# A change to a kernel

A Trainium2 kernel in raw Bass. Each change is traced through the code before it is run; then its result is given, and at the end why.

## The inputs

From the reference program:

~~~python
D_MODEL = 1024
BATCH = 1
SEQ = 256
DEPTH = 2
PLE_DIM = 256
EPS = 1e-6
N_ATTN_HEADS = 8
N_BUCKETS = 32
MAX_DISTANCE = 128
SC_WIDTH = D_MODEL // 2
CONV_WIDTH = 3
SWA_HEADS = N_ATTN_HEADS
SWA_KV_HEADS = 2
SWA_HEAD_DIM = (D_MODEL // 2) // SWA_HEADS
SWA_WINDOW = 128
SWA_BLOCK = 128
SWA_Q_WIDTH = SWA_HEADS * SWA_HEAD_DIM
SWA_KV_WIDTH = SWA_KV_HEADS * SWA_HEAD_DIM
D_IN_EVEN = 3 * SC_WIDTH + SWA_Q_WIDTH + 2 * SWA_KV_WIDTH
MOBA_HEADS = N_ATTN_HEADS
MOBA_HEAD_DIM = D_MODEL // MOBA_HEADS
MOBA_BLOCK = 256
MOBA_TOPK = 3
MOBA_Q_CHUNK = 32
D_FF = ((8 * D_MODEL // 3 + 127) // 128) * 128
N_EXPERTS = 8
TOP_K = 2
D_FF_EXPERT = 7 * D_MODEL // 2
N_EVEN = (DEPTH + 1) // 2
N_ODD = DEPTH // 2
kernel_name = "hybrid_conv_swa_moba_moe_trunk"
_drawn_inputs = setup_inputs
def setup_inputs(seed: int = 0) -> dict:
    key = jax.random.key(seed)
    ks = iter(jax.random.split(key, 40))
    f32 = jnp.float32
    def dense(shape, fan_in):
        return jax.random.normal(next(ks), shape, f32) * (fan_in ** -0.5)
    def gain(shape):
        return 1.0 + 0.05 * jax.random.normal(next(ks), shape, f32)
    return {
        "x": jax.random.normal(next(ks), (BATCH, SEQ, D_MODEL), f32),
        "p": jax.random.normal(next(ks), (DEPTH, BATCH, SEQ, PLE_DIM), f32),
        "rel_bias": 0.5 * jax.random.normal(next(ks), (N_BUCKETS, N_ATTN_HEADS), f32),
        "final_norm": gain((D_MODEL,)),
        "e_norm_mix": gain((N_EVEN, D_MODEL)),
        "e_w_in": dense((N_EVEN, D_MODEL, D_IN_EVEN), D_MODEL),
        "e_conv_w": dense((N_EVEN, CONV_WIDTH, SC_WIDTH), CONV_WIDTH),
        "e_sinks": 0.5 * jax.random.normal(next(ks), (N_EVEN, SWA_HEADS), f32),
        "e_w_out": dense((N_EVEN, SC_WIDTH + SWA_Q_WIDTH, D_MODEL), SC_WIDTH + SWA_Q_WIDTH),
        "e_norm_ffn": gain((N_EVEN, D_MODEL)),
        "e_ffn_gate": dense((N_EVEN, D_MODEL, D_FF), D_MODEL),
        "e_ffn_up": dense((N_EVEN, D_MODEL, D_FF), D_MODEL),
        "e_ffn_down": dense((N_EVEN, D_FF, D_MODEL), D_FF),
        "e_norm_ple": gain((N_EVEN, D_MODEL)),
        "e_ple_gate": dense((N_EVEN, D_MODEL, D_MODEL), D_MODEL),
        "e_ple_proj": dense((N_EVEN, PLE_DIM, D_MODEL), PLE_DIM),
        "o_norm_mix": gain((N_ODD, D_MODEL)),
        "o_w_qkv": dense((N_ODD, D_MODEL, 3 * D_MODEL), D_MODEL),
        "o_w_o": dense((N_ODD, D_MODEL, D_MODEL), D_MODEL),
        "o_norm_ffn": gain((N_ODD, D_MODEL)),
        "o_router": dense((N_ODD, D_MODEL, N_EXPERTS), D_MODEL),
        "o_exp_gate": dense((N_ODD, N_EXPERTS, D_MODEL, D_FF_EXPERT), D_MODEL),
        "o_exp_up": dense((N_ODD, N_EXPERTS, D_MODEL, D_FF_EXPERT), D_MODEL),
        "o_exp_down": dense((N_ODD, N_EXPERTS, D_FF_EXPERT, D_MODEL), D_FF_EXPERT),
        "o_norm_ple": gain((N_ODD, D_MODEL)),
        "o_ple_gate": dense((N_ODD, D_MODEL, D_MODEL), D_MODEL),
        "o_ple_proj": dense((N_ODD, PLE_DIM, D_MODEL), PLE_DIM),
    }
def setup_inputs(seed=0):
    import zlib
    import numpy as np
    out = dict(_drawn_inputs(seed))
    spreads = {}
    factors = {'e_sinks': 4.742, 'o_norm_ple': 66.872, 'e_norm_ple': 3.262, 'o_norm_mix': 2.96}
    for name, (base, spread) in spreads.items():
        noise = np.random.default_rng([zlib.crc32(name.encode()), seed]).standard_normal(out[name].shape)
        drawn = base * np.exp(spread * noise) if base else spread * noise
        out[name] = jnp.asarray(drawn.astype(out[name].dtype))
    for name, factor in factors.items():
        out[name] = (out[name] * factor).astype(out[name].dtype)
    return out
~~~

## The kernel

This version passes the check below. Parts that the changes do not touch are left out, as marked.

~~~python
from contextlib import ExitStack
import numpy as np
import concourse.bass as bass
from concourse import mybir
F32 = mybir.dt.float32
F32R = mybir.dt.float32r
I32 = mybir.dt.int32
U32 = mybir.dt.uint32
ALU = mybir.AluOpType
ACT = mybir.ActivationFunctionType
AX = mybir.AxisListType.X
P = 128
SEQ, D, HEADS, BUCKETS, PLE = 256, 1024, 8, 32, 256
TT = SEQ // P
KC = D // P
# ... lines 16 to 25 left out
EXPERTS, TOP_K, D_FFE = 8, 2, 3584
CUT = 7 * P
# ... lines 28 to 30 left out
DUOS = EXPERTS // 2
EXTRA = 4
MOST = DUOS + EXTRA
SMALL = P // 2
OTHERS = EXPERTS - 1
WIDE_RANKS = DUOS - 1
SMALL_ROWS = MOST * P
ROWS = SMALL_ROWS + MOST * SMALL
LAST_AT = 2 * MOST
TILE = 2048
RAW, HI, LO = 6, 4, 3
# ... lines 42 to 47 left out
PROJ1_T = OUT1_T + 4
# ... lines 49 to 60 left out
assert all(CYCLE % n == 0 for n in (RAW, HI, LO)) and STEP_TILES % len(RING) == 0 and STEP_WIDE % CYCLE == 0
assert all((MOE_T + i) % RAW == RING[i] for i in range(RAW))
C_IDENT, C_TRI, C_IOTA, C_ONES = 0, P, 2 * P, 3 * P
# ... lines 64 to 72 stand in the diff
    c[:, C_TRI:C_TRI + P] = np.arange(P)[:, None] < np.arange(P)[None]
    c[:, C_IOTA:C_IOTA + P] = np.arange(P)
    c[:, C_ONES:C_ONES + P] = 1.0
# ... lines 76 to 83 stand in the diff
    bucket = np.where(dist < exact, dist, np.minimum(far, BUCKETS - 1))
    oh = np.zeros((BUCKETS + 1, 2, DIAGS), np.float32)
# ... lines 86 to 91 left out
def trunk(nc, x, p, rel_bias, final_norm, e_norm_mix, e_w_in, e_conv_w, e_sinks, e_w_out,
          e_norm_ffn, e_ffn_gate, e_ffn_up, e_ffn_down, e_norm_ple, e_ple_gate, e_ple_proj,
          o_norm_mix, o_w_qkv, o_w_o, o_norm_ffn, o_router, o_exp_gate, o_exp_up, o_exp_down,
          o_norm_ple, o_ple_gate, o_ple_proj, consts, onehots, out):
# ... lines 96 to 103 stand in the diff
            return ctx.enter_context(nc.sbuf_tensor(name, shape, dt))
        def sem(name):
            return ctx.enter_context(nc.semaphore(name))
# ... lines 107 to 110 left out
        xn = sb("xn", [P, TT, D])
# ... lines 112 to 128 left out
        cst = sb("cst", [P, C_END])
# ... lines 130 to 139 left out
        work = sb("work", [P, 6 * D])
# ... lines 141 to 155 left out
        conv_a = work[:, 3712:4224].rearrange("p (j t) -> p j t", j=2)
        q1T = work[:, 0:2 * D].rearrange("p (j t) -> p j t", j=HEADS)
        k1T = work[:, 2 * D:4 * D].rearrange("p (j t) -> p j t", j=HEADS)
# ... lines 159 to 171 stand in the diff
        x_small = scores.rearrange("p b n -> p (b n)")[:, 0:KC * SMALL].rearrange("p (k t) -> p k t", k=KC)
        hidT_s = scores.rearrange("p b n -> p (b n)")[:, KC * SMALL:KC * SMALL + CUT].rearrange("p (q t) -> p q t", q=PARTS)
# ... lines 174 to 177 left out
        route = work[:, 4 * D:5 * D]
        logitT = work[0:2 * EXPERTS, 5 * D:5 * D + SEQ]
        ffn_silu = work[:, 0:D].rearrange("p (t n) -> p t n", t=TT)
# ... lines 181 to 193 stand in the diff
        iota = cst[:, C_IOTA:C_IOTA + P]
        E = EXPERTS
        R = lambda a, n: route[:, a:a + n]
# ... lines 197 to 206 left out
        before = cst[:, C_BEFORE:C_EIDX].rearrange("p (e f) -> p e f", e=E)
        eidx = cst[:, C_EIDX:C_STACK]
        count, over, orank, erank, room = R(116, 8), R(124, 8), R(132, 8), R(140, 8), R(148, 8)
        O = OTHERS
        more = R(288, O * O).rearrange("p (e f) -> p e f", e=O)
        same = R(340, O * O).rearrange("p (e f) -> p e f", e=O)
        by_rank = R(392, O * O).rearrange("p (r e) -> p r e", r=O)
        rank_ids = R(444, O * O).rearrange("p (r e) -> p r e", r=O)
# ... lines 215 to 227 stand in the diff
        picked = R(832, 32).rearrange("p (k t e) -> p k t e", k=TOP_K, t=TT)
        base, lift, rows = R(864, 8), R(872, 8), R(880, 4).rearrange("p (k t) -> p k t", k=TOP_K)
        gated = R(888, 32).rearrange("p (k t e) -> p k t e", k=TOP_K, t=TT)
# ... lines 231 to 233 left out
        bank = [banks[i // 2][:, i % 2 * HALF:(i % 2 + 1) * HALF] for i in range(8)]
# ... lines 235 to 245 left out
        rrow_ready, rrow_made, rows_scaled = sem("rrow_ready"), sem("rrow_made"), sem("rows_scaled")
# ... lines 247 to 269 left out
        chosen_ready, ranks_ready, jobs_ready = sem("chosen_ready"), sem("ranks_ready"), sem("jobs_ready")
        pick_made, gather_ready, xg_hi_made, xg_lo_made = sem("pick_made"), sem("gather_ready"), sem("xg_hi_made"), sem("xg_lo_made")
        job_read = sem("job_read")
        pickT_ready, place_made = sem("pickT_ready"), sem("place_made")
        e_silu_made, e_hid_made = sem("e_silu_made"), sem("e_hid_made")
        hidT_ready, hidT_hi_made, hidT_lo_made = sem("hidT_ready"), sem("hidT_hi_made"), sem("hidT_lo_made")
# ... lines 276 to 287 stand in the diff
        h_weighted, early_out, late_out = sem("h_weighted"), sem("early_out"), sem("late_out")
# ... lines 289 to 291 left out
        def last_duo(eng):
            eng.wait_ge(count_ready, 1)
# ... lines 294 to 342 left out
        def _(sp):
            def load(n, src):
                if n >= RAW:
                    sp.wait_ge(lo_made, n - RAW + 1)
# ... lines 347 to 354 left out
            for t in range(TT):
                sp.dma_start(h[:, t], x[0, t * P:(t + 1) * P, :]).then_inc(x_loaded[t], 16)
# ... lines 357 to 394 left out
            def slot_free(i, j, b):
                was = i - len(RING)
                if j is None and was < SKIP:
                    if i - SKIP < RAW:
                        sp.wait_ge(lo_made, MOE_T - RAW + (i - SKIP) + 1)
                    elif i - SKIP == RAW:
                        sp.wait_ge(logitT_ready, 1)
                    else:
                        sp.wait_ge(tile_used, MOE_T)
# ... lines 404 to 406 left out
                if was in wide_tiles(j):
                    sp.wait_ge(lo_made, wide_no(wide_tiles(j).index(was), j, b) + 1)
                else:
                    sp.wait_ge(tile_used, tile_at(was, j, b) + 1)
# ... lines 411 to 430 left out
            def wide_of(j):
                return sp.value_load(job_int[0:1, bass.ds(j, 1)], min_val=0, max_val=EXPERTS - 1)
# ... lines 433 to 441 stand in the diff
            first_small = sp.value_load(job_int[0:1, MOST:MOST + 1], min_val=0, max_val=EXPERTS - 1)
# ... lines 443 to 450 left out
            def pair(j):
                wide, small = wide_of(j), small_of(j)
                superstep(wide, 1, small, 0, small, j, 1)
                sp.wait_ge(jobs_ready, 1)
# ... lines 455 to 465 left out
            for i in range(4):
                sp.wait_ge(tile_used, tile_at(STEP_TILES + i, last, 1) + 1)
                place_tile(RING[i], rows_of(o_ple_gate[0], i))
            for b in range(4):
                t, half = b // 2, b % 2
                cols = slice(half * HALF, (half + 1) * HALF)
                sp.wait_ge(late_out if t else early_out, half + 1)
                sp.dma_start(out[0, t * P:(t + 1) * P, cols], xn[:, t, cols]).then_inc(out_stored, 16)
            sp.wait_ge(out_stored, 16 * 4)
        @block.gpsimd
        def _(pool):
# ... lines 477 to 487 left out
            pool.dma_start(sink[:, :], bass.AP(tensor=e_sinks.tensor, offset=0, ap=[[0, P], [1, HEADS]])).then_inc(aux_loaded, 16)
# ... lines 489 to 495 left out
            def link(ins):
                ins.then_inc(pool_step, 1)
                steps[0] += 1
                pool.wait_ge(pool_step, steps[0])
            def sum_experts(*pairs):
                for n in (4, 2, 1):
                    for src, dst in pairs:
                        lead = (slice(None),) * (len(src.shape) - 1)
                        to = src[lead + (slice(0, n),)] if n > 1 else dst
                        ins = pool.tensor_tensor(to, src[lead + (slice(0, n),)], src[lead + (slice(n, 2 * n),)], ALU.add)
                    link(ins)
            def rank_experts():
# ... lines 508 to 520 stand in the diff
                        ins = pool.tensor_tensor(terms[:, q, t], of_slot, of[:, t].unsqueeze(1).broadcast_to((P, slots, E)), ALU.mult)
# ... lines 522 to 534 stand in the diff
                link(pool.tensor_tensor(spill, pos1, room.unsqueeze(1).broadcast_to((P, TT, E)), ALU.subtract))
                pool.tensor_scalar(spill, spill, 0.5, None, ALU.is_gt)
                for k in range(TOP_K):
# ... lines 538 to 552 left out
                link(ins)
                for k in range(TOP_K):
# ... lines 555 to 587 stand in the diff
                pool.wait_ge(y_rows_stored, 1)
                for k in range(TOP_K):
# ... lines 590 to 593 left out
                pool.wait_ge(rows_added, 1)
            def load_gain(i):
                pool.dma_start(gain, bass.AP(tensor=gains[i].tensor, offset=gains[i].offset, ap=[[0, P], [1, D]]))\
# ... lines 597 to 607 stand in the diff
        def _(act):
            act.dma_start(oh, onehots).then_inc(diag_in_loaded, 16)
            act.dma_start(rel[0:BUCKETS, :], rel_bias).then_inc(diag_in_loaded, 16)
            act.dma_start(rel[BUCKETS:BUCKETS + 1, :], consts[0:1, C_ONES:C_ONES + HEADS]).then_inc(diag_in_loaded, 16)
            act.dma_start(cst[:, :], consts).then_inc(cst_loaded, 16)
            def split(n, at=None, rounds=None, size=TILE):
                at = n if at is None else at
                rounds = n // RAW if rounds is None else rounds
                act.wait_ge(tile_loaded[at % RAW], 16 * rounds + 16)
                act.activation(w_hi[:, at % HI, 0:size], raw[:, at % RAW, 0:size], ACT.Copy).then_inc(hi_made, 1)
# ... lines 618 to 802 left out
            def last_square(k, b, cols, to):
                act.wait_ge(h_ready, 4 * 5 + k)
                at = slice(b % 2 * HALF + cols.start, b % 2 * HALF + cols.stop)
                act.activation(xn[:, b // 2, at], h[:, b // 2, at], ACT.Square, scale=(2 * D) ** -0.5,
                               accum_out=ssq[:, to, b // 2:b // 2 + 1]).then_inc(squares_made, 1)
            def early_half(half):
# ... lines 809 to 811 left out
                act.activation(xn[:, 0, cols], hg[:, 0, cols], ACT.Copy, scale=rstd[:, 0:1]).then_inc(early_out, 1)
# ... lines 813 to 831 left out
            act.wait_ge(zero_rows_made, 1)
            act.dma_start(y_dram[(DUOS - 1) * P:MOST * P, :].rearrange("(j p) d -> p j d", p=P),
                          zero_rows.unsqueeze(1).broadcast_to((P, EXTRA + 1, D))).then_inc(y_stored, 16)
            act.dma_start(y_dram[SMALL_ROWS + (DUOS - 1) * SMALL:, :].rearrange("(j p) d -> p j d", p=SMALL),
                          zero_rows[0:SMALL].unsqueeze(1).broadcast_to((SMALL, EXTRA + 1, D))).then_inc(y_stored, 16)
# ... lines 837 to 842 left out
            split(PLE0_T + 4 + HI)
# ... lines 844 to 850 stand in the diff
                    act.activation(q1T[:, 2 * pair:2 * pair + 2], bank[i % 4][:, :].rearrange("p (j t) -> p j t", j=2),
# ... lines 852 to 869 left out
            act.activation(logitT, bank[0][0:2 * EXPERTS, 0:SEQ], ACT.Copy).then_inc(logitT_made, 1)
            act.wait_ge(rstd_made, 5)
            for t in range(TT):
                act.activation(xn[:, t], h[:, t], ACT.Copy, scale=rstd[:, t:t + 1]).then_inc(rows_scaled, 1)
# ... lines 874 to 879 left out
            def projected(b):
                act.wait_ge(*((tile_used, PROJ1_T + 1) if b == 3 else (proj_ready, b + 1)))
                act.activation(proj1[:, b], bank[b][:, :], ACT.Copy).then_inc(proj_made, 1)
            def gathered(half, j=None):
                act.wait_ge(gather_ready, half + 1 if j is None else 3 * j + (half + 1))
                src = bank[half + (4 if j is None else 0)]
                for k in range(4 * half, 4 * half + 4):
                    ins = act.activation(xw_hi[:, k], src[:, k % 4 * P:(k % 4 + 1) * P], ACT.Copy,
                                         scale=gainT[:, k, 4:5])
                ins.then_inc(xg_hi_made, 1)
            def gathered_small(j=None):
                act.wait_ge(gather_ready, 3 if j is None else 3 * j + 3)
# ... lines 892 to 903 left out
            def next_wide(w, j, b):
                used(wide_tiles(j)[w - HI], j, b)
                split_wide(w, j, b)
# ... lines 907 to 938 left out
            def step_of(b, j, first=False, final=False):
                next_wide(4, j, b)
                if first:
                    y_wide(j, tile_at(47, j, 1))
                    act.wait_ge(y_made, 2 * j + 2)
                    act.dma_start(y_dram[bass.ds(j * P, P), :], y_sb).then_inc(y_stored, 16)
# ... lines 945 to 952 left out
                if first:
                    act.wait_ge(s_y_made, 2 * j + 2)
                    for half in range(2):
                        act.dma_start(y_dram[bass.ds(j * SMALL + SMALL_ROWS, SMALL), half * HALF:(half + 1) * HALF],
                                      y_s[half * SMALL:(half + 1) * SMALL]).then_inc(y_stored, 16)
                for w in range(9, 16):
                    next_wide(w, j, b)
                second_part(j, b, turn_next=b == 1 and not final, placing=final)
                if final:
                    return
# ... lines 963 to 969 stand in the diff
                used(15, None, None)
# ... lines 971 to 977 left out
                for w in range(18, 24):
# ... lines 979 to 988 stand in the diff
                step_of(1, j)
# ... lines 990 to 1010 left out
        def _(pe):
# ... lines 1012 to 1318 left out
            def gate(i, n, at):
# ... lines 1320 to 1325 left out
                hi, lo = w_tile(at, D)
# ... lines 1327 to 1386 left out
            logits(range(KC), x_lo, x_lo_made).then_inc(logitT_ready, 1)
# ... lines 1388 to 1394 stand in the diff
                w = w_tile(PROJ1_T, D)
# ... lines 1396 to 1405 left out
            pe.matmul(bank[5][:, 8:16], tri, chosen[1], start=True, stop=False)
# ... lines 1407 to 1416 stand in the diff
                    if c % 4 == 3:
                        mm.then_inc(gather_ready, 1)
            def gather_small():
                pe.wait_ge(pick_made, 2 * TT)
                for c in range(KC):
                    for t in range(TT):
# ... lines 1423 to 1437 stand in the diff
                for half, t in QUARTERS:
# ... lines 1439 to 1464 left out
            def wide_up(first, k, i, j, b, rows=None):
                w = wide_tiles(j).index(i)
                hi, lo = wide_tile(w, CUT // 2)
# ... lines 1468 to 1485 left out
                product(xw_hi, lo, stop=k == KC - 1).then_inc(tile_used, 1)
# ... lines 1487 to 1515 left out
            def small_down(k, i, j, b):
# ... lines 1517 to 1520 left out
                for kk in range(chunks):
                    for half in range(2):
                        mm = pe.matmul(bank[4][half * SMALL:(half + 1) * SMALL, :], hidT_s[:, 2 * (k % 4) + kk, rows],
                                       w[:, kk, half * HALF:(half + 1) * HALF], start=(k, kk) == (0, 0), stop=(k, kk) == (7, chunks - 1),
# ... lines 1525 to 1531 stand in the diff
                mm.then_inc(pickT_ready, 1)
            def second_part(j, b, start, stop, turn_next=False, final=False):
# ... lines 1534 to 1546 left out
                for k in range(KC):
                    small_up(k, 36 + k, j, b)
# ... lines 1549 to 1555 stand in the diff
                    if final and k == 6:
                        turn_hid(s + 1)
                    wide_down(k, 40 + k, j, b, start, stop)
            def step_of(b, j, first=False, final=False):
# ... lines 1560 to 1563 left out
                for k in range(KC):
                    if k == 2:
                        turn_hid(s)
# ... lines 1567 to 1577 stand in the diff
                pe.wait_ge(s_y_made, s)
                if first:
                    pe.wait_ge(xg_hi_made, 3 * j + 6)
# ... lines 1581 to 1590 stand in the diff
            for i in range(16, 32):
# ... lines 1592 to 1617 left out
        def _(ve):
            steps = [0]
            def link(ins):
                ins.then_inc(vec_step, 1)
                steps[0] += 1
                ve.wait_ge(vec_step, steps[0])
            def split(n, at=None, size=TILE):
                at = n if at is None else at
                if at is not n or n >= LO:
                    ve.wait_ge(tile_used, n - LO + 1)
                ve.wait_ge(hi_made, n + 1)
                ve.tensor_tensor(w_lo[:, at % LO, 0:size], raw[:, at % RAW, 0:size], w_hi[:, at % HI, 0:size], ALU.subtract)\
                    .then_inc(lo_made, 1)
# ... lines 1631 to 1645 left out
            def rstd_diag():
                for t in range(TT):
                    ve.tensor_scalar(rdiag[:, t * P:(t + 1) * P], ident, rstd[:, t:t + 1], None, ALU.mult).then_inc(rdiag_made, 1)
            def lows(i, halves=(0, 1), pairs=(0, 1)):
                for k in [4 * half + c for half in halves for c in range(2 * pairs[0], 2 * pairs[-1] + 2)]:
                    ve.wait_ge(x_hi_made, KC * i + k // 2 * 2 + 2)
                    if i == 4:
                        if k % 2 == 0:
                            ve.tensor_tensor(x_lo[:, k:k + 2, :], bank[TURN_BANKS[i][k // 2]][:, :].rearrange("p (k t) -> p k t", k=2),
                                             x_hi[:, k:k + 2, :], ALU.subtract).then_inc(x_lo_made, 2)
                        continue
                    src = bank[TURN_BANKS[i][k // 2]][:, (k % 2) * SEQ:(k % 2 + 1) * SEQ]
                    ve.scalar_tensor_tensor(out=x_lo[:, k, :], in0=src, scalar=gainT[:, k, i:i + 1], in1=x_hi[:, k, :],
                                            op0=ALU.mult, op1=ALU.subtract).then_inc(x_lo_made, 1)
# ... lines 1660 to 1674 left out
            def last_embed():
                parts = ((0, 0, HALF), (1, 0, HALF), (2, 0, HALF), (3, 0, HALF // 2), (3, HALF // 2, HALF))
                for k, (b, start, stop) in enumerate(parts):
# ... lines 1678 to 1683 left out
                    ve.tensor_tensor(h[:, t, at], h[:, t, at], sig[:, b, start:stop], ALU.add).then_inc(h_ready, 1)
# ... lines 1685 to 1692 left out
            def add_banks(first, done, n, quarters=QUARTERS):
                for half, t in quarters:
                    wait_sum(ve, done, 2 * t + half, n)
                    at, src = h[:, t, half * HALF:(half + 1) * HALF], bank[first + 2 * t + half][:, :]
                    ve.tensor_tensor(at, at, src, ALU.add).then_inc(h_ready, 1)
            def attention(layer, scale, lead, extra, early=lambda hd: None):
# ... lines 1699 to 1718 left out
                def output(hd):
                    ve.wait_ge(oT_hi_made, first + hd + 1)
                    dst, src = head_out(layer, hd, m_lo)
                    ve.tensor_tensor(dst, src, head_out(layer, hd, m_hi)[0], ALU.subtract).then_inc(oT_lo_made, 1)
# ... lines 1723 to 1877 left out
            def embed():
                for q, (half, t) in enumerate(QUARTERS):
# ... lines 1880 to 1884 left out
                    ve.tensor_tensor(at, at, sig[:, b], ALU.add).then_inc(h_ready, 1)
# ... lines 1886 to 1898 left out
            def scale_k(i):
                pair, part = i // 3, i % 3
                if part == 0:
# ... lines 1902 to 1904 left out
                    ve.tensor_tensor(k1T[:, 2 * pair:2 * pair + 2], bank[i % 4][:, :].rearrange("p (j t) -> p j t", j=2),
                                     rrow[:, :].unsqueeze(1).broadcast_to((P, 2, SEQ)), ALU.mult).then_inc(k1_made, 1)
# ... lines 1907 to 1930 left out
            ve.tensor_tensor(tmp2, tmp2, before.unsqueeze(1).broadcast_to((P, TT, E, E)), ALU.mult).then_inc(tied, 1)
# ... lines 1932 to 1935 left out
            ve.tensor_scalar(chosen, rank, TOP_K - 0.5, None, ALU.is_lt).then_inc(chosen_ready, 1)
# ... lines 1937 to 1945 left out
            for t in range(TT):
                ve.tensor_scalar(pick[:, t], iota, pos1[:, t, 0:1], -1.0, ALU.subtract, ALU.is_equal).then_inc(pick_made, 1)
            def rank_counts():
                ve.memset(job_int[:, :], 0)
                link(ve.memset(erank[:, 0:1], -1.0))
                mine = count[:, 1:].unsqueeze(2).broadcast_to((P, O, O))
                other = count[:, 1:].unsqueeze(1).broadcast_to((P, O, O))
                ve.tensor_tensor(more, other, mine, ALU.is_gt)
                link(ve.tensor_tensor(same, other, mine, ALU.is_equal))
                link(ve.tensor_tensor(same, same, before[:, 1:, 1:], ALU.mult))
                link(ve.tensor_tensor(more, more, same, ALU.add))
# ... lines 1957 to 1962 left out
            def name_experts():
# ... lines 1964 to 1966 left out
                ve.tensor_copy(job_int[:, MOST:MOST + DUOS], ids[0:1, WIDE_RANKS:]).then_inc(ids_ready, 1)
                for t in range(TT):
                    ve.tensor_scalar(pick_s[:, t], iota[:, 0:SMALL], small_pos[:, t:t + 1], -1.0, ALU.subtract, ALU.is_equal)                        .then_inc(pick_made, 1)
            def count_pairs():
# ... lines 1971 to 1974 left out
                ve.tensor_scalar(job_int[:, LAST_AT:LAST_AT + 1], extras[0:1], float(DUOS - 1), None, ALU.add).then_inc(count_ready, 1)
            def share_routes():
                ve.wait_ge(gates_made, 1)
# ... lines 1978 to 1991 stand in the diff
                for k in range(4 * half, 4 * half + 4):
                    ins = ve.scalar_tensor_tensor(out=xw_lo[:, k], in0=src[:, k % 4 * P:(k % 4 + 1) * P],
                                                  scalar=gainT[:, k, 4:5], in1=xw_hi[:, k], op0=ALU.mult, op1=ALU.subtract)
                ins.then_inc(xg_lo_made, 1)
            def scattered(quarters):
                for half, t in quarters:
                    ve.wait_ge(scatter_ready, QUARTERS.index((half, t)) + 1)
                    at = h[:, t, half * HALF:(half + 1) * HALF]
                    ve.tensor_tensor(at, at, scatter_bank[half, t], ALU.add).then_inc(h_ready, 1)
            def add_rows(t, k):
                if (t, k) == (0, 0):
                    ve.wait_ge(y_gathered, 16 * TOP_K * TT)
                link(ve.scalar_tensor_tensor(out=h[:, t], in0=y_of[k][t], scalar=gate_of[:, k, t:t + 1], in1=h[:, t],
                                             op0=ALU.mult, op1=ALU.add))
            def lo(w, j=None, b=None):
                back, size = w - LO, wide_size(w % STEP_WIDE)
                i = wide_tiles(j)[w] if w < STEP_WIDE else STEP_TILES + WIDE_AT[w - STEP_WIDE]
                if back < 0 and j is None:
                    ve.wait_ge(tile_used, wide_no(back) + 1)
                elif back < 0:
                    ve.wait_ge(tile_used, tile_at(STEP_TILES + back, j, b + (-1)) + 1)
                else:
                    ve.wait_ge(tile_used, tile_at(wide_tiles(j)[back], j, b) + 1)
                ve.wait_ge(hi_made, wide_no(w, j, b) + 1)
                ve.tensor_tensor(w_lo[:, (MOE_T + w) % LO, 0:size], ring[RING[i % len(RING)]][:, 0:size],
                                 w_hi[:, (MOE_T + w) % HI, 0:size], ALU.subtract).then_inc(lo_made, 1)
# ... lines 2018 to 2023 left out
            def low_wide(g, j, b):
                ve.wait_ge(hidT_hi_made, 2 * steps_done(j, b) + (g + 1))
                at = slice(g * PARTS, (g + 1) * PARTS)
                ve.tensor_tensor(hidT_lo[:, at], turned(2 * g if j is None else g), hidT_hi[:, at], ALU.subtract).then_inc(hidT_lo_made, 1)
# ... lines 2028 to 2032 left out
            def small_sums(used_no, keep=None):
# ... lines 2034 to 2037 left out
                else:
                    ve.tensor_tensor(y_s, y_s, bank[4], ALU.add).then_inc(s_y_made, 1)
            def second_part(j, b, turn_next=False, adding=False):
# ... lines 2041 to 2050 left out
                if adding:
                    for k in range(TOP_K):
                        add_rows(1, k)
                    ve.sem_inc(rows_added, 1)
# ... lines 2055 to 2058 left out
            def step_of(b, j, first=False, final=False):
                for w in range(LO, 8):
                    lo(w, j, b)
                if final:
                    for k in range(TOP_K):
# ... lines 2064 to 2070 stand in the diff
                    return
# ... lines 2072 to 2085 stand in the diff
            count_pairs()
# ... lines 2087 to 2089 left out
            for w in range(11, 16):
                lo(w)
# ... lines 2092 to 2097 stand in the diff
            last = last_duo(ve)
# ... lines 2099 to 2105 stand in the diff
            nj = last + 1
# ... lines 2107 to 2139 left out
~~~

## The check

Each version is built for the chip and then run in the instruction-level simulator with its race detector on. The run must end, and the outputs must be finite and agree with the reference within bounds. A version can fail by a data race, a semaphore race, a deadlock, NaN or inf, wrong values, a read of memory that it has not written, or a refusal by the build. The simulator fills memory that was never written with NaN and refuses most reads of bytes that still belong to an earlier tile.

## Change 1, to the kernel above

~~~diff
--- before.py
+++ after.py
@@ -64,9 +64,7 @@
 C_BEFORE = 4 * P
 C_EIDX = C_BEFORE + EXPERTS * EXPERTS
 C_STACK = C_EIDX + EXPERTS
-C_TOKEN = C_STACK + EXPERTS
-ID = 16
-C_END = C_TOKEN + SEQ // P * ID
+C_END = C_STACK + EXPERTS
 def shape_constants():
     c = np.zeros((P, C_END), np.float32)
     c[:, C_IDENT:C_IDENT + P] = np.eye(P)
@@ -76,8 +74,7 @@
     e = np.arange(EXPERTS)
     c[:, C_BEFORE:C_EIDX] = (e[None] < e[:, None]).reshape(-1)
     c[:, C_EIDX:C_STACK] = e
-    c[:, C_TOKEN:C_END] = np.arange(P)[:, None] + np.repeat(np.arange(0, SEQ, P), ID)[None]
-    c[0:2 * EXPERTS, C_STACK:C_TOKEN] = np.concatenate([np.eye(EXPERTS)] * 2)
+    c[0:2 * EXPERTS, C_STACK:C_END] = np.concatenate([np.eye(EXPERTS)] * 2)
     dist = np.arange(DIAGS) - (P - 1)
     exact = BUCKETS // 2
     far = exact + (np.log(np.maximum(dist, exact) / exact) / np.log(P / exact) * (BUCKETS - exact)).astype(int)
@@ -96,8 +93,6 @@
     gains = [e_norm_mix[0:1], e_norm_ffn[0:1], e_norm_ple[0:1], o_norm_mix[0:1], o_norm_ffn[0:1],
              o_norm_ple[0:1], final_norm.rearrange("(a d) -> a d", a=1)]
     diag_dram = nc.dram_tensor("diag_scratch", (HEADS, 2 * DIAGS), F32, kind="Internal").ap()
-    xn_dram = nc.dram_tensor("xn_scratch", (SEQ, D), F32, kind="Internal").ap()
-    ids_dram = nc.dram_tensor("ids_scratch", (ROWS, ID), U32, kind="Internal").ap()
     y_dram = nc.dram_tensor("y_scratch", (ROWS, D), F32, kind="Internal").ap()
     with ExitStack() as ctx:
         def sb(name, shape, dt=F32):
@@ -159,13 +154,14 @@
         v1 = work[:, 4 * D:6 * D].rearrange("p (t n) -> p t n", t=TT)
         hid = work[:, 0:UP]
         sig = work[:, 2 * D:4 * D].rearrange("p (b n) -> p b n", b=4)
-        xg_sb = work[:, 4 * D:5 * D]
         zero_rows = work[:, 4 * D:5 * D]
         y_of = [[xn[:, 0], xn[:, 1]], [bias.rearrange("p h m -> p (h m)")[:, 2 * D:3 * D], work[:, 4 * D:5 * D]]]
         y_sb = work[:, 2 * D:3 * D]
         y_s = work[:, 3 * D:3 * D + HALF]
         pick = work[:, 3 * D:3 * D + 2 * P].rearrange("p (t s) -> p t s", t=TT)
         pick_s = work[:, 3 * D + 2 * P:3 * D + 3 * P].rearrange("p (t s) -> p t s", t=TT)
+        next_pick = work[:, 4 * D:4 * D + 2 * P].rearrange("p (t s) -> p t s", t=TT)
+        next_pick_s = work[:, 4 * D + 2 * P:4 * D + 3 * P].rearrange("p (t s) -> p t s", t=TT)
         pick_g = work[:, 2 * D:2 * D + 4 * P].rearrange("p (q t s) -> p q t s", q=2, t=TT)
         place = work[:, 3 * D + 4 * P:4 * D]
         hid_s = work[:, 5 * D:5 * D + CUT]
@@ -181,13 +177,10 @@
         ffn_hid = work[:, D:2 * D].rearrange("p (t n) -> p t n", t=TT)
         ffn_hi = [m_hi[:, 4 * i:4 * i + 4] for i in range(2)]
         ffn_lo = [m_lo[:, 4 * i:4 * i + 4] for i in range(2)]
-        jobs = sb("jobs", [P, EXTRA + 1, 2, 2, TT])
+        jobs = sb("jobs", [P, MOST, 2, 2, TT])
         job = sb("job", [P, 1, 2, 2, TT])
         job_int = sb("job_int", [1, LAST_AT + 1], I32)
         row_of = sb("row_of", [P, TOP_K, TT], U32)
-        token = sb("token", [P, TT, ID], U32)
-        wide_ids = sb("wide_ids", [P, ID], U32)
-        small_ids = sb("small_ids", [SMALL, ID], U32)
         gate_of = sb("gate_of", [P, TOP_K, TT])
         table_probe = sb("table_probe", [1, 5])
         ident = cst[:, C_IDENT:C_IDENT + P]
@@ -215,13 +208,13 @@
         ids, extras = R(496, O), R(504, 1)
         small_terms = R(506, TT * O).rearrange("p (t e) -> p t e", t=TT)
         small_pos = R(520, TT)
-        slots = EXTRA + 2
-        of_slot = R(528, slots * E).rearrange("p (o e) -> p o e", o=slots)
-        terms = R(576, 4 * slots * E).rearrange("p (q t o e) -> p q t o e", q=2, t=TT, o=slots)
-        room_terms = R(160, slots * E).rearrange("p (o e) -> p o e", o=slots)
+        slots = 2 * DUOS + EXTRA
+        of_slot = R(576, slots * E).rearrange("p (o e) -> p o e", o=slots)
+        terms = work[:, 3584:3584 + 4 * slots * E].rearrange("p (q t o e) -> p q t o e", q=2, t=TT, o=slots)
+        room_terms = R(672, slots * E).rearrange("p (o e) -> p o e", o=slots)
         id_terms = R(208, EXTRA * E).rearrange("p (o e) -> p o e", o=EXTRA)
-        sums = R(240, 4 * slots).rearrange("p (q t o) -> p q t o", q=2, t=TT)
-        slot_room, extra_ids = R(264, slots), R(272, EXTRA)
+        sums = R(288, 4 * slots).rearrange("p (q t o) -> p q t o", q=2, t=TT)
+        slot_room, extra_ids = R(240, slots), R(272, EXTRA)
         spill = R(768, 16).rearrange("p (t e) -> p t e", t=TT)
         home = R(784, 16).rearrange("p (t e) -> p t e", t=TT)
         mine = R(800, 32).rearrange("p (k t e) -> p k t e", k=TOP_K, t=TT)
@@ -276,12 +269,10 @@
         y_made, scatter_ready = sem("y_made"), sem("scatter_ready")
         s_silu_made, s_hid_made = sem("s_silu_made"), sem("s_hid_made")
         s_turned, s_hidT_made, s_y_made = sem("s_turned"), sem("s_hidT_made"), sem("s_y_made")
-        rows_added = sem("rows_added")
+        rows_added, place_ready = sem("rows_added"), sem("place_ready")
         ids_ready = sem("ids_ready")
-        zero_rows_made, ids_zeroed, rows_made = sem("zero_rows_made"), sem("ids_zeroed"), sem("rows_made")
-        ranked, pool_step, count_ready, xg_free = sem("ranked"), sem("pool_step"), sem("count_ready"), sem("xg_free")
-        ids_scattered, xg_loaded = sem("ids_scattered"), sem("xg_loaded")
-        token_made, xn_stored, ids_loaded = sem("token_made"), sem("xn_stored"), sem("ids_loaded")
+        zero_rows_made, rows_made = sem("zero_rows_made"), sem("rows_made")
+        ranked, pool_step, count_ready = sem("ranked"), sem("pool_step"), sem("count_ready")
         y_stored, y_rows_stored, y_gathered = sem("y_stored"), sem("y_rows_stored"), sem("y_gathered")
         out_stored = sem("out_stored")
         sum_ready = sem("sum_ready")
@@ -433,9 +424,6 @@
             def small_of(j):
                 return sp.value_load(job_int[0:1, bass.ds(j + MOST, 1)], min_val=0, max_val=EXPERTS - 1)
             up(eg, 0, 0, SKIP, None, None)
-            for t in range(TT):
-                sp.wait_ge(rows_scaled, t + 1)
-                sp.dma_start(xn_dram[t * P:(t + 1) * P, :], xn[:, t]).then_inc(xn_stored, 16)
             for k in range(2):
                 load_part(eu[0, 0, :, k:k + 1], OPEN_UP[k], None, None)
             sp.wait_ge(ids_ready, 1)
@@ -508,13 +496,15 @@
                 link(pool.tensor_tensor(over_pairs, before, over.unsqueeze(1).broadcast_to((P, E, E)), ALU.mult))
                 sum_experts((over_pairs, orank.unsqueeze(2)))
             def fill_slots():
-                pool.tensor_scalar(of_slot[:, 0], erank, float(WIDE_RANKS - 1), None, ALU.is_equal)
-                pool.tensor_scalar(of_slot[:, 1], erank, float(OTHERS - 1), None, ALU.is_equal)
+                for j in range(DUOS):
+                    pool.tensor_scalar(of_slot[:, j], erank, float(j - 1), None, ALU.is_equal)
+                    pool.tensor_scalar(of_slot[:, DUOS + j], erank, float(WIDE_RANKS + j), None, ALU.is_equal)
                 for o in range(EXTRA):
-                    ins = pool.tensor_scalar(of_slot[:, 2 + o], orank, float(o), None, ALU.is_equal)
+                    ins = pool.tensor_scalar(of_slot[:, 2 * DUOS + o], orank, float(o), None, ALU.is_equal)
                 link(ins)
-                link(pool.tensor_tensor(of_slot[:, 2:], of_slot[:, 2:], over.unsqueeze(1).broadcast_to((P, EXTRA, E)), ALU.mult))
-                pool.tensor_tensor(id_terms, of_slot[:, 2:], eidx.unsqueeze(1).broadcast_to((P, EXTRA, E)), ALU.mult)
+                spilled = of_slot[:, 2 * DUOS:]
+                link(pool.tensor_tensor(spilled, spilled, over.unsqueeze(1).broadcast_to((P, EXTRA, E)), ALU.mult))
+                pool.tensor_tensor(id_terms, spilled, eidx.unsqueeze(1).broadcast_to((P, EXTRA, E)), ALU.mult)
                 pool.tensor_tensor(room_terms, of_slot, room.unsqueeze(1).broadcast_to((P, slots, E)), ALU.mult)
                 for q, of in enumerate((pos1, gate)):
                     for t in range(TT):
@@ -522,13 +512,15 @@
                 link(ins)
                 sum_experts((id_terms, extra_ids.unsqueeze(2)), (room_terms, slot_room.unsqueeze(2)),
                             *((terms[:, q, t], sums[:, q, t].unsqueeze(2)) for q in range(2) for t in range(TT)))
-                link(pool.tensor_tensor(sums[:, 0, :, 2:], sums[:, 0, :, 2:],
-                                        slot_room[:, 2:].unsqueeze(1).broadcast_to((P, TT, EXTRA)), ALU.subtract))
-                pool.memset(jobs[:, 1:, 1, 0], -1.0)
-                pool.memset(jobs[:, 1:, 1, 1], 0.0)
+                link(pool.tensor_tensor(sums[:, 0, :, 2 * DUOS:], sums[:, 0, :, 2 * DUOS:],
+                                        slot_room[:, 2 * DUOS:].unsqueeze(1).broadcast_to((P, TT, EXTRA)), ALU.subtract))
+                pool.memset(jobs[:, DUOS:, 1, 0], -1.0)
+                pool.memset(jobs[:, DUOS:, 1, 1], 0.0)
                 for q in range(2):
-                    pool.tensor_scalar(jobs[:, 0, :, q].rearrange("p s t -> p t s"), sums[:, q, :, 0:2], float(q - 1), None, ALU.add)
-                    ins = pool.tensor_scalar(jobs[:, 1:, 0, q].rearrange("p o t -> p t o"), sums[:, q, :, 2:], float(q - 1), None, ALU.add)
+                    for s in range(2):
+                        pool.tensor_scalar(jobs[:, 0:DUOS, s, q].rearrange("p j t -> p t j"), sums[:, q, :, s * DUOS:(s + 1) * DUOS],
+                                           float(q - 1), None, ALU.add)
+                    ins = pool.tensor_scalar(jobs[:, DUOS:, 0, q].rearrange("p o t -> p t o"), sums[:, q, :, 2 * DUOS:], float(q - 1), None, ALU.add)
                 link(ins)
                 pool.tensor_copy(job_int[:, DUOS:MOST], extra_ids[0:1]).then_inc(jobs_ready, 1)
             def find_rows():
@@ -555,33 +547,12 @@
                     sum_experts((gated[:, k], gate_of[:, k].unsqueeze(2)), (picked[:, k], rows[:, k].unsqueeze(2)))
                 pool.tensor_scalar(row_of[:, :, :], rows, float(P - 1), None, ALU.add).then_inc(rows_made, 1)
             def route_rows():
-                pool.wait_ge(ids_zeroed, 16)
                 pool.wait_ge(ranked, TT)
                 rank_experts()
                 find_rows()
-                pool.wait_ge(token_made, 1)
                 pool.wait_ge(rows_made, 1)
-                for k in range(TOP_K):
-                    for t in range(TT):
-                        pool.indirect_dma_start(ids_dram, bass.IndirectOffsetOnAxis(ap=row_of[:, k, t:t + 1], axis=0),
-                                                token[:, t], None).then_inc(ids_scattered, 16)
-                pool.wait_ge(ids_scattered, 16 * TOP_K * TT)
-                pool.wait_ge(xn_stored, 16 * TT)
                 fill_slots()
                 last = last_duo(pool)
-                pool.wait_ge(jobs_ready, 1)
-                with pool.Fori(0, last) as j:
-                    pool.wait_ge(gather_ready, 3 * j + 3)
-                    pool.sem_inc(xg_free, 1)
-                    pool.dma_start(wide_ids[:, :], ids_dram[bass.ds((j + 1) * P, P), :]).then_inc(ids_loaded, 16)
-                    pool.dma_start(small_ids[:, :], ids_dram[bass.ds((j + 1) * SMALL + SMALL_ROWS, SMALL), :]).then_inc(ids_loaded, 16)
-                    pool.wait_ge(ids_loaded, 32 * j + 32)
-                    pool.sem_inc(xg_free, 1)
-                    pool.indirect_dma_start(xg_sb, None, xn_dram, bass.IndirectOffsetOnAxis(ap=wide_ids[:, 0:1], axis=0)).then_inc(xg_loaded, 16)
-                    pool.wait_ge(gather_ready, 3 * j + 5)
-                    pool.sem_inc(xg_free, 1)
-                    pool.indirect_dma_start(xg_sb[0:SMALL], None, xn_dram, bass.IndirectOffsetOnAxis(ap=small_ids[:, 0:1], axis=0))\
-                        .then_inc(xg_loaded, 16)
                 pool.wait_ge(y_stored, 48 * last + 32)
                 pool.wait_ge(gather_ready, 3 * last + 3)
                 pool.sem_inc(y_rows_stored, 1)
@@ -597,11 +568,6 @@
                     .then_inc(gain_loaded, 16)
             pool.wait_ge(x_lo_made, 2 * KC)
             pool.memset(zero_rows, 0.0).then_inc(zero_rows_made, 1)
-            pool.wait_ge(zero_rows_made, 1)
-            pool.dma_start(ids_dram.rearrange("(p j) n -> p (j n)", p=P),
-                           zero_rows[:, 0:ROWS // P * ID].bitcast(U32)).then_inc(ids_zeroed, 16)
-            pool.tensor_scalar(token[:, :, :], cst[:, C_TOKEN:C_END].rearrange("p (t n) -> p t n", n=ID), 0.0, None, ALU.add)\
-                .then_inc(token_made, 1)
             route_rows()
             load_gain(6)
         @block.scalar
@@ -844,7 +810,6 @@
             def qkv_tile(i):
                 act.wait_ge(tile_used, QKV_T + i + 1)
                 if i == 2:
-                    act.wait_ge(ids_zeroed, 16)
                     act.wait_ge(y_stored, 32)
                 pair, part = i // 3, i % 3
                 if part == 1:
@@ -963,7 +928,10 @@
                 for w in range(STEP_WIDE, STEP_WIDE + HI):
                     next_wide(w, j, b)
             def opening():
-                for w in range(4, 10):
+                next_wide(4, None, None)
+                next_wide(5, None, None)
+                gathered(1)
+                for w in range(6, 10):
                     next_wide(w, None, None)
                 gathered_small()
                 next_wide(10, None, None)
@@ -979,10 +947,11 @@
                     next_wide(w, None, None)
                 for w in range(STEP_WIDE, STEP_WIDE + HI):
                     next_wide(w, None, None)
+            projected(0)
+            projected(1)
             gathered(0)
-            for b in range(4):
-                projected(b)
-            gathered(1)
+            projected(2)
+            projected(3)
             step(PROJ1_T)
             opening()
             for j in range(DUOS - 2):
@@ -1388,7 +1357,7 @@
             pe.wait_ge(logitT_made, 1)
             for t in range(TT):
                 mm = pe.matmul(bank[5][:, t * EXPERTS:(t + 1) * EXPERTS], logitT[:, t * P:(t + 1) * P],
-                               cst[0:2 * EXPERTS, C_STACK:C_TOKEN], start=True, stop=True)
+                               cst[0:2 * EXPERTS, C_STACK:C_END], start=True, stop=True)
             mm.then_inc(logits_ready, 1)
             def proj(kk, banks):
                 wait_tile(PROJ1_T)
@@ -1407,10 +1376,10 @@
             pe.matmul(bank[5][:, 8:16], ones, chosen[0], start=False, stop=True)
             pe.matmul(bank[5][:, 16:24], ones, chosen[0], start=True, stop=False)
             pe.matmul(bank[5][:, 16:24], ones, chosen[1], start=False, stop=True).then_inc(ranks_ready, 1)
-            def gather_first():
+            def gather_first(half):
                 pe.wait_ge(pick_made, TT)
                 pe.wait_ge(rows_scaled, TT)
-                for c in range(KC):
+                for c in range(4 * half, 4 * half + 4):
                     for t in range(TT):
                         mm = pe.matmul(bank[4 + c // 4][:, (c % 4) * P:(c % 4 + 1) * P], xn[:, t, c * P:(c + 1) * P],
                                        pick[:, t], start=t == 0, stop=t == TT - 1)
@@ -1423,15 +1392,20 @@
                         mm = pe.matmul(bank[6][:, c * SMALL:(c + 1) * SMALL], xn[:, t, c * P:(c + 1) * P],
                                        pick_s[:, t], start=t == 0, stop=t == TT - 1)
                 mm.then_inc(gather_ready, 1)
-            def turn_rows(j):
-                pe.wait_ge(xg_loaded, 32 * j - 16)
+            def gather_rows(j):
+                pe.wait_ge(pick_made, 2 * TT + 2 * j - 1)
                 for c in range(KC):
-                    mm = pe.transpose(bank[c // 4][:, (c % 4) * P:(c % 4 + 1) * P], xg_sb[:, c * P:(c + 1) * P], ident)
+                    for t in range(TT):
+                        mm = pe.matmul(bank[c // 4][:, (c % 4) * P:(c % 4 + 1) * P], xn[:, t, c * P:(c + 1) * P],
+                                       next_pick[:, t], start=t == 0, stop=t == TT - 1)
                     if c % 4 == 3:
                         mm.then_inc(gather_ready, 1)
-            def turn_small():
+            def gather_few(j):
+                pe.wait_ge(pick_made, 2 * TT + 2 * j)
                 for c in range(KC):
-                    mm = pe.transpose(bank[5][:, c * SMALL:(c + 1) * SMALL], xg_sb[0:SMALL, c * P:(c + 1) * P], cst[0:SMALL, C_IDENT:C_IDENT + SMALL])
+                    for t in range(TT):
+                        mm = pe.matmul(bank[5][:, c * SMALL:(c + 1) * SMALL], xn[:, t, c * P:(c + 1) * P],
+                                       next_pick_s[:, t], start=t == 0, stop=t == TT - 1)
                 mm.then_inc(gather_ready, 1)
             def scatter_wide(j):
                 pe.wait_ge(place_made, 1)
@@ -1525,7 +1499,7 @@
                                        tile_position=(0, half * SMALL), skip_group_check=True)
                 mm.then_inc(tile_used, 1)
             def turn_places():
-                pe.wait_ge(pick_made, 4 * TT)
+                pe.wait_ge(place_ready, 1)
                 for q in range(2):
                     for t in range(TT):
                         mm = pe.transpose(bank[0][:, (2 * q + t) * P:(2 * q + t + 1) * P], pick_g[:, q, t], ident)
@@ -1549,7 +1523,7 @@
                     if k == 1 and (turn_next or final):
                         pe.wait_ge(hidT_lo_made, 2 * s + 2)
                         if turn_next:
-                            turn_rows(j + 1)
+                            gather_rows(j + 1)
                         else:
                             turn_places()
                 for k in range(4, 8):
@@ -1567,11 +1541,9 @@
                     wide_up(0, k, k, j, b)
                 pe.wait_ge(s_hidT_made, s)
                 for k in range(8):
-                    if first and k == 1:
-                        pe.wait_ge(xg_loaded, 32 * j + 32)
                     small_down(k, 8 + k, j, b)
                     if first and k == 1:
-                        turn_small()
+                        gather_few(j + 1)
                 pe.wait_ge(e_silu_made, 2 * s + 2)
                 for k in range(KC):
                     wide_up(0, k, 16 + k, j, b)
@@ -1581,10 +1553,12 @@
                     pe.wait_ge(y_made, 2 * j + 2)
                 second_part(j, b, start=first, stop=not first, turn_next=not first and not final, final=final)
             proj(1, (0, 1))
-            gather_first()
+            gather_first(0)
             proj(1, (2, 3))
             for k in range(KC):
                 wide_up(0, k, SKIP + k, None, None, rows=0)
+                if k == 1:
+                    gather_first(1)
                 if k == 5:
                     gather_small()
             pe.wait_ge(xg_hi_made, 3)
@@ -1978,14 +1952,21 @@
                 for t in range(TT):
                     ve.tensor_scalar(gate[:, t], ex[:, t], rden[:, t:t + 1], None, ALU.mult).then_inc(ranked, 1)
             def gated_picks(j):
-                ve.tensor_copy(job[:, :, :, :, :], jobs[:, bass.ds(j - (DUOS - 1), 1), :, :, :]).then_inc(job_read, 1)
-                ve.wait_ge(job_read, 1)
+                ve.tensor_copy(job[:, :, :, :, :], jobs[:, bass.ds(j, 1), :, :, :]).then_inc(job_read, 1)
+                ve.wait_ge(job_read, j + 1)
                 for q, n in ((0, P), (1, SMALL)):
                     for t in range(TT):
                         for at in range(0, P, n):
                             ins = ve.tensor_scalar(pick_g[:, q, t, at:at + n], iota[:, 0:n], job[:, 0, q, 0, t:t + 1], job[:, 0, q, 1, t:t + 1],
                                                    ALU.is_equal, ALU.mult)
-                        ins.then_inc(pick_made, 1)
+                ins.then_inc(place_ready, 1)
+            def next_picks(j):
+                ve.tensor_copy(job[:, :, :, :, :], jobs[:, bass.ds(j, 1), :, :, :]).then_inc(job_read, 1)
+                ve.wait_ge(job_read, j)
+                for q, to, n in ((0, next_pick, P), (1, next_pick_s, SMALL)):
+                    for t in range(TT):
+                        ins = ve.tensor_scalar(to[:, t], iota[:, 0:n], job[:, 0, q, 0, t:t + 1], None, ALU.is_equal)
+                    ins.then_inc(pick_made, 1)
             def gathered(half, j=None):
                 ve.wait_ge(xg_hi_made, half + 1 if j is None else 3 * j + (half + 1))
                 src = bank[half + (4 if j is None else 0)]
@@ -2064,7 +2045,11 @@
                         add_rows(0, k)
                 lo(8, j, b)
                 small_sums(tile_at(15, j, b), None if first else j)
-                for w in range(9, 16):
+                for w in range(9, 12):
+                    lo(w, j, b)
+                if not first and not final:
+                    next_picks(j + 1)
+                for w in range(12, 16):
                     lo(w, j, b)
                 second_part(j, b, turn_next=not first and not final, adding=final)
                 if final:
@@ -2072,14 +2057,14 @@
                 for w in range(STEP_WIDE, STEP_WIDE + LO):
                     lo(w, j, b)
             split(OUT1_T + 2 + LO)
+            rank_counts()
             gathered(0)
-            gathered(1)
             split(OUT1_T + 3 + LO)
-            split(PROJ1_T + LO)
-            rank_counts()
-            lo(3)
             rank_experts()
             name_experts()
+            split(PROJ1_T + LO)
+            lo(3)
+            gathered(1)
             lo(4)
             lo(5)
             lo(6)
@@ -2092,6 +2077,7 @@
             second_part(None, None)
             for w in range(STEP_WIDE, STEP_WIDE + LO):
                 lo(w)
+            ve.wait_ge(jobs_ready, 1)
             for j in range(DUOS - 2):
                 step_of(1, j)
                 step_of(2, j, first=True)
@@ -2099,7 +2085,6 @@
             with ve.Fori(DUOS - 2, last) as j:
                 step_of(1, j)
                 step_of(2, j, first=True)
-            ve.wait_ge(jobs_ready, 1)
             ve.wait_ge(y_stored, 48 * last + 32)
             gated_picks(last)
             step_of(1, last, final=True)
~~~

### Trace

1. The diff in order.
   - Constants: `C_TOKEN` and `ID` go; the stack ends at `C_END`.
   - DRAM: `xn_dram` and `ids_dram` go.
   - Views of `work`: `xg_sb` goes; `next_pick` is columns 4096:4352 and `next_pick_s` 4352:4480.
   - Tiles: `jobs` gets MOST = 8 entries; the token and id tiles go.
   - Route scratch: `slots` = 12; `of_slot`, `terms`, `room_terms`, `sums`, `slot_room` move.
   - Semaphores: `place_ready` is added, the id and `xg` ones go.
   - sp: the xn stores go. Pool: `fill_slots` fills every duo; the row-gather loop and id scatter go.
   - act: the `ids_zeroed` wait goes; `gathered(0)` and `gathered(1)` move.
   - pe: `gather_first(half)` is split in two; `gather_rows` and `gather_few` replace the transposes; `turn_places` waits on `place_ready`.
   - ve: `next_picks`, new `job_read` values, opening reordered, `jobs_ready` wait moved earlier.

2. Scratch columns. `of_slot` is R 576:672, `room_terms` 672:768, and `spill` starts at 768. `id_terms` is 208:240, `slot_room` 240:252, `extra_ids` 272:276, `sums` 288:336. All are disjoint. `sums` covers `more` (288:337), which ve uses in ranking. Pool enters after `pool.wait_ge(ranked, TT)`. `share_routes` raises `ranked`, and none of the printed ve calls before `count_pairs()` is that function, so it follows `rank_experts` and `name_experts`. The overlap closes there.

3. `terms` is `work` 3584:3968. `pick_s` ends at 3456, `y_s` at 3584 and `pick_g` at 2560. `place` (3584:4096) is the end placement, written after `gated_picks(last)`, which needs jobs. `k1T` and `sig` also cover it: k1T's attention precedes the logits, and the shown sig use is the PLE stages. No live reader appears in print.

4. Contents of `jobs`. For duo j the wide slot is `erank == j-1` (-1, 0, 1, 2) and the small one is `erank == 3+j` (3 to 6). `erank[:,0]` is -1, so j = 0 is expert 0. At j = 3 this gives 2 and 6, as the removed lines had. Positions get `q-1` = -1 and gates 0. An unrouted token becomes -1 and matches no iota value. An extra gets pos1 - room - 1, negative for tokens that did not spill. An unused extra has all-zero terms and gives -1. The small half of extras is set to -1 and 0. Views `p j t -> p t j` are [P,2,4] on both sides.

5. Do `next_picks` writes hit live route data? Columns 4096:4480 are R 0:384, with counts, sums and ids. ve now has `ve.wait_ge(jobs_ready, 1)` before `step_of(1, 0)`, and `jobs_ready` comes from the last op of `fill_slots`, after every pool reader. That pool op needs `ranked` and nothing from the duo loop, so the earlier wait has no cycle.

6. `job_read` values. `next_picks(1)` waits 1, `next_picks(2)` waits 2, and in general J waits J. With last = 3, three copies precede `gated_picks(3)`, which waits 4. At last = 7 it is 8. The counts match.

7. `pick_made` values. `pick` gives 2 and `pick_s` gives 4; each `next_picks(J)` adds 2. `gather_rows(1)` waits 5, `gather_few(1)` waits 6; J = 3 gives 9 and 10; J = 7 gives 17 and 18. Neither wait can be met by another phase. The old 4*TT wait of `turn_places` would be wrong now, but it reads `place_ready`, raised by the last `pick_g` op.

8. Can `next_picks(J+1)` overwrite picks that PE still reads? `gather_few(J)` sits in `step_of(2, J-1)`. Before `next_picks(J+1)`, ve runs lo(9) to lo(11) of `step_of(1, J)`, waiting `tile_used` for wide tiles 6 to 8 of that step. PE raises those later in program order; the Trainium skill (TensorE page) states that matmuls complete in program order. The wait covers the read.

9. `xn` must now live through the loop. The printed overwriter is the y gather into `y_of[0]`, after `pool.wait_ge(gather_ready, 3 * last + 3)`. `gather_ready` is 3 from the opening plus 3 per J up to last, so that is the final `gather_few`. The same wait protects `work[4D:5D]`, the target of `y_of[1][1]`. Left-out aliases of `xn` cannot be checked.

10. PSUM. `gather_rows` writes banks 0 and 1, `gather_few` bank 5, as the transposes did. Each t = 0 start is followed at once by t = 1 in the same columns, so clearing the bank's bits for the next c loses no open sum; the data stay, as the PSUM page says. Operands are [128,128] against N = 128 or 64, fp32 SBUF, legal. The removed `xg_loaded` waits chained only to PE's own `gather_ready` and DMAs, so no ordering of bank readers went with them.

11. Opening cycle test. PE: proj(0,1), gather half 0, proj(2,3), wide tiles 0 and 1, gather half 1, tile 2 on. act: projected 0 and 1, `gathered(0)`, projected 2 and 3, `step(PROJ1_T)`, next_wide 4 and 5, `gathered(1)`. next_wide(5) waits for wide tile 1, which PE uses before gathering half 1. ve: `gathered(0)`, lo of tile 1, picks, lo of tile 2, lo(3) after tile 0, `gathered(1)`, lo(4) after tile 1. PE tiles 2 and 3 need only lo 2 and 3. Chunk 4 needs half 1, which act and ve can supply by then. No cycle shows, provided the left-out wait inside `wide_up` is per half. Those lines are left out; two separate increments of `xg_hi_made` and `xg_lo_made` suit it.

12. Bank 5 half gather: the router counts in bank 5 were read before the picks, as `gather_first` waits `pick_made`. The bank that `wide_up` uses in the opening is in left-out lines. `gather_small` at k = 5 waits for 4 picks; `name_experts` now runs before lo(2), so they exist.

13. Removed blocks. The id zeroing read `zero_rows`; act's two y stores still do, and `act.wait_ge(y_stored, 32)` still guards that area. sp's removed stores leave no waiter. Tile space shrinks: `jobs` adds 24 columns, the id tiles free more.

14. Weighing: every counter and reuse in print agrees. The riskiest new access is `next_picks` writing over the route scratch, closed by `ve.wait_ge(jobs_ready, 1)`; the residual doubt is the hidden wait and bank of `wide_up` in the opening. The forecast is a pass.

Verdict before the run: it passes the check (chance of passing: 79 in 100).

### Result

The version passed the check.

## Why change 1 passed

A near version failed with a data race:

~~~text
RaceCondition: Single-core race (core 0)
WRITE(work) without proper synchronization with prior op READ(work) which is Pool instruction #77, but this WRITE is only synchronized with Pool instructions through #73.
Prior Instruction I-2512 :  PL TensorScalarPtr out=[dt.float32@work_set+4912:[[6144, 128], [1, 16]]] in=[dt.float32@work_set+4144:[[6144, 128], [1, 16]], 1] op0=AluOpType.is_equal reverse0=False op1=AluOpType.bypass reverse1=False apply_transpose=False is_tensor_scalar_addr=False is_scalar_tensor_tensor=False is_tensor_tensor_scan=False negate_second_output=False 
[cut]
~~~

From that version to this one (the hunks that bear on the fault; 5 others are left out):

~~~diff
--- before.py
+++ after.py
@@ -550,7 +550,7 @@
                 pool.wait_ge(ranked, TT)
                 rank_experts()
-                fill_slots()
                 find_rows()
                 pool.wait_ge(rows_made, 1)
+                fill_slots()
                 last = last_duo(pool)
                 pool.wait_ge(y_stored, 48 * last + 32)
~~~

The change puts `next_pick` at `work` columns 4096:4352, over the route scratch. The first `next_picks` write must therefore follow Pool's last read there. Two things give that order. VectorE runs `ve.wait_ge(jobs_ready, 1)` before its duo loop, and `route_rows` runs `find_rows()`, then `pool.wait_ge(rows_made, 1)`, then `fill_slots()`, whose last operation raises `jobs_ready`. That one increment then stands for the reads of both functions.

The near version called `fill_slots()` before `find_rows()`, so `jobs_ready` fired while `find_rows` had still to run. Its message fits. Pool #77 is an `is_equal` reading 16 columns at 4144 (R 48:64, inside `next_pick`) and writing 4912 (R 816:832, the second half of `mine`). The write is synchronized only through #73. From #73, likely the `jobs_ready` copy, the printed subtract and `is_gt` on `spill` plus one compare for k = 0 would lead to #77, the compare for k = 1. The message does not name the writing instruction; a `next_pick` write is likely.

The rule comes from the message and the code: a wait covers Pool only up to the instruction that raised the semaphore, so later reads are unordered. The five other hunks are not printed; the heading above the diff counts them as not bearing on the fault.

The trace in hindsight. The forecast was right. Step 5 decided it: `jobs_ready` comes "after every pool reader". It did not name `find_rows`, whose place before `fill_slots` makes that true.
Step 2: "`sums` covers `more` (288:337)" is false by one column; `sums` ends at 336.
Step 10: "chained only to PE's own `gather_ready` and DMAs" is false; those row gathers also followed `rows_made`, `fill_slots` and `jobs_ready`. The new VectorE wait restores that order for the picks.
Step 9: "The printed overwriter is the y gather" is false. The gather's own lines are left out, and ScalarE's `last_square` and `early_half` write `xn` in print; the waits printed around them belong to the end of the kernel, and the pass bears their order out.
Step 2 placed the `share_routes` call, step 11 the tile numbering and the waits in `wide_up`, and step 12 the early read of the counts in bank 5, all from left-out lines. The pass settles the opening's waits and bank use for the simulator; the chip was not run.

To carry over. When a new buffer is laid over scratch that another engine reads, list that engine's reads in program order and check that the last one is, or precedes, the instruction that raises the semaphore the writer waits on, and that this instruction is a compute instruction, as here, or stands behind a wait or an explicit drain on that engine that covers those reads.
